# A change to a kernel

A Trainium2 kernel in raw Bass. Each change is traced through the code before it is run; then its result is given, and at the end why.

## The inputs

From the reference program:

~~~python
D_MODEL = 1024
BATCH = 1
SEQ = 256
DEPTH = 2
CONV_CH = 512
N_HEADS = 8
HEAD_DIM = 64
ATTN_CH = N_HEADS * HEAD_DIM
D_MIX = CONV_CH + ATTN_CH
D_IN = 2 * CONV_CH + 3 * ATTN_CH
CONV_K = 31
GRID_W = 64
WIN_R = 8
WIN_C = 16
Q_CB = 16
N_CB = GRID_W // Q_CB
BAND_C = Q_CB + WIN_C
D_FF = 2816
N_EXPERTS = 8
TOP_K = 2
D_FF_EXPERT = 3584
MOE_BLK = 128
N_DENSE = (DEPTH + 1) // 2
N_MOE = DEPTH // 2
D_PLE = 256
LN_EPS = 1e-5
DEEPNORM_ALPHA = (2.0 * DEPTH) ** 0.25
DEEPNORM_BETA = (8.0 * DEPTH) ** -0.25
CTX_LEN = 256
ATT_HEADS = 8
ATT_KV_HEADS = 2
ATT_HEAD_DIM = 64
ATT_WIDTH = ATT_HEADS * ATT_HEAD_DIM
KV_WIDTH = ATT_KV_HEADS * ATT_HEAD_DIM
WINDOW = 128
BLOCK = 128
ROPE_BASE = 10000.0
M_HEADS = 4
M_HEAD_DIM = 128
M_WIDTH = M_HEADS * M_HEAD_DIM
CONV_K_2 = 5
CHUNK = 128
N_DIR = 2
MIX_WIDTH = ATT_WIDTH + M_WIDTH
EPS = 1e-6
IN_COLS = 2 * ATT_WIDTH + 2 * KV_WIDTH + 5 * M_WIDTH + 2 * N_DIR * M_HEADS
_drawn_inputs = setup_inputs
def setup_inputs(seed=0):
    out = dict(first_inputs(seed))
    for name, value in second_inputs(seed + 1).items():
        if name != "x":
            out[name + "_2"] = value
    return out
def setup_inputs(seed=0):
    import zlib
    import numpy as np
    out = dict(_drawn_inputs(seed))
    spreads = {}
    factors = {'b_in': 4.811,
     'conv_b': 4.771,
     'conv_ln_g': 8.0,
     'conv_ln_b': 8.0,
     'rpb': 8.0,
     'ple_gate_b': 8.0,
     'b_ada_2': 5.401,
     'norm_g_2': 8.0,
     'conv_b_2': 176.654,
     'sink_2': 8.0,
     'head_g_2': 8.0,
     'final_g_2': 23.657}
    for name, (base, spread) in spreads.items():
        noise = np.random.default_rng([zlib.crc32(name.encode()), seed]).standard_normal(out[name].shape)
        drawn = base * np.exp(spread * noise) if base else spread * noise
        out[name] = __import__('jax').numpy.asarray(drawn.astype(out[name].dtype))
    for name, factor in factors.items():
        out[name] = (out[name] * factor).astype(out[name].dtype)
    return out
~~~

## The kernel

This version passes the check below. Parts that the changes do not touch are left out, as marked.

~~~python
from contextlib import ExitStack
import numpy as np
import concourse.bass as bass
from concourse import mybir
F32 = mybir.dt.float32
ALU = mybir.AluOpType
ACT = mybir.ActivationFunctionType
AX = mybir.AxisListType
P = 128
T = 256
TT = T // P
D = 1024
# ... lines 13 to 62 left out
NORMS = ["in", "conv0", "ln1_0", "ln2_0", "conv1", "ln1_1", "ln2_1", "rms0", "rms1", "final"]
OUTS = [n for n in NORMS if not n.startswith("conv")]
def moe_order():
    for n in range(STEPS + 1):
# ... lines 67 to 77 left out
        elif i == 1:
# ... lines 79 to 84 left out
def ring_places():
    places, had = [], {}
    for n in range(UNITS):
        if n < MOE_START:
            slot = n % SLOTS
        elif n < MOE_END:
# ... lines 91 to 123 left out
def const_columns():
    c = Columns()
    for name, n in (("ones", P), ("ident", P), ("zeros", P), ("tri_f", P), ("eps5", 1), ("eps6", 1), ("one", 1), ("fold", COL),
# ... lines 127 to 131 left out
PC, CN = param_columns(), const_columns()
def build(nc, weights, params, consts, x_t, ctx_t, p_t, rel, out):
    with ExitStack() as ctx:
        def sb(name, shape):
            return ctx.enter_context(nc.sbuf_tensor(name, shape, F32))
        ring = sb("ring", [P, SLOTS, UC])
        par = sb("par", [P, PC.n])
        con = sb("con", [P, CN.n])
# ... lines 140 to 144 left out
        ps = ctx.enter_context(nc.psum_tensor("ps", [P, 8, 512], F32))
# ... lines 146 to 158 left out
        cut = carver(small, 400)
# ... lines 160 to 169 left out
        cut = carver(work, WORK)
# ... lines 171 to 195 left out
        cut = carver(relb.rearrange("p a b c -> p (a b c)"), TT * HEADS * T)
        xg, little_y = cut(KC, SEL), cut(512)
        little_s, little_at = cut(2, COL), cut(2, COL)
        cut = carver(ple.rearrange("p a b -> p (a b)"), KC * T)
        sel_t, y_sb = cut(PAIRS + 1, T), cut(D)
        cut = carver(h_tok.rearrange("p a b -> p (a b)"), TT * D)
        pair_s, pair_a, pair_at, little_part = cut(2, GW), cut(2, GW), cut(2, GW), cut(512)
        cut = carver(work[:, GLU + 2 * UC:PROB - TT * HEADS * T], 1144)
        sel, gate_row = cut(TT, SEL), cut(T)
        cut = carver(work[:, TAIL:], WORK - TAIL)
# ... lines 206 to 210 left out
        cut = carver(work, WORK)
# ... lines 212 to 231 left out
        m_run, m_end, m_row, nm_row, c_max, a_max = (cut(8) for _ in range(6))
        ex, wt_pair = cut(4, 8), cut(2, 4, 8)
        den, rms_s, rms_i = cut(M_HEADS), cut(4 * M_HEADS), cut(4 * M_HEADS)
        cut = carver(work[:, pre_at:pre_at + 8 * 2 * SEG2], 8 * 2 * SEG2)
        amask, decay = cut(8, P), cut(8, P)
        num, first_inter_s = cut(M_HEADS, M_DH + 1), cut(M_HEADS, M_DH + 1)
        cut = carver(work[:, aq_at:aq_at + 2560], 2560)
# ... lines 239 to 263 left out
        bank_full = [ctx.enter_context(nc.semaphore(f"bank_full{i}")) for i in range(8)]
        block = ctx.enter_context(nc.Block())
        N_INPUTS, N_LATE = 3, 3
        RING = ring_places()
        placed = {}
        ident, ones, zeros = con[:, CN.all("ident")], con[:, CN.all("ones")], con[:, CN.all("zeros")]
        def up_sum(i, z=None):
            v = wsum[:, 1024 * i:1024 * i + 1024].rearrange("p (a b) -> p a b", b=2 * P)
            return v if z is None else v[:, :, z * P:z * P + P]
        def down_sum(g, i):
            at = 2048 * (g % 2) + 512 * i
            return wsum[:, at:at + 512]
        def normk(name):
            return NORMS.index(name) + 1
        def chunks_of(name):
            return CC if name.startswith("conv") else KC
        def before(name):
            return sum(chunks_of(n) for n in NORMS[:NORMS.index(name)])
        def outk(name, chunk=KC - 1):
            return OUTS.index(name) * KC + chunk + 1
        def source(name, c):
            if name.startswith("ln1"):
                return s["mix_added"], KC * int(name[-1]) + c + 1
            if name == "rms0":
                return s["norm_out"], outk("ln2_1", c)
            if name in ("rms1", "final"):
                return s["x_added"], KC * (name == "final") + c + 1
            return s["norm_src"], 1 + ["conv0", "ln2_0", "conv1", "ln2_1"].index(name)
        def att_pairs(l):
            return [(l, i, qt) for i in range(CC) for qt in range(4 if l == 0 else 2)]
        def att_rounds(l):
            return len(att_pairs(l)) + 4
        ATT = {it: n + 1 for n, it in enumerate(att_pairs(0) + att_pairs(1))}
        def share(n, rounds, total):
            return (n + 1) * total // rounds - n * total // rounds
        finished = {}
        SCAN_YIELDS, SCAN_START = 4 * 6, {0: 4, 1: 4}
        ORDER = ([2, 3, 0, 1], [3, 2, 1, 0])
        def step_no(l, j):
            return 4 * l + j + 1
        def scan_no(l, j, d):
            return 8 * l + 2 * j + d + 1
        def state_no(l, j, d):
            return 7 * l + 1 if j < 0 else 7 * l + 2 + 2 * j + d
        def key_no(l, j, d):
            return 6 * l + 2 * j + d + 1
        def has_rows(l, j, d):
            return l == 0 or ORDER[d][j] < TT
        DOWN_READ = {i: ("down_read", n + 1) for n, i in enumerate((6, 7, 5, 2, 4, 3))}
        DOWN_READ[1] = ("snap_out", 4 * UP_PAIRS + 1)
        ROW = {}
        for l in range(DEPTH):
            for j in range(4):
                for d in range(2):
                    if has_rows(l, j, d):
                        ROW[l, j, d] = len(ROW) + 1
        @block.tensor
        def _(eng):
            count = [0] * 8
            readers = [None] * 8
            unit_no = [0]
            release, held = [0], [0]
            def fill(key, bank, read_by):
                if readers[bank] is not None:
                    eng.wait_ge(*readers[bank])
                count[bank] += 1
                placed[key] = (bank, count[bank])
                readers[bank] = read_by
                return ps[:, bank, :]
            def next_unit(beside=False):
                slot, count, _ = RING[unit_no[0]]
                unit_no[0] += 1
                eng.wait_ge(weights_in[slot], 16 * count)
                if not beside:
                    release[0], held[0] = held[0], 0
                held[0] += 1
                return slot_view(slot)
            def mm(o, lhs, rhs, start, stop, **kw):
                ins = eng.matmul(o, lhs, rhs, start=start, stop=stop, **kw)
                if release[0]:
# ... lines 344 to 351 stand in the diff
                        if k > 1:
# ... lines 353 to 364 stand in the diff
                    eng.wait_ge(s["norm_out"], outk(fresh[0], c))
                    if fresh[0].startswith("rms"):
                        eng.wait_ge(s["norm_out_a"], KC * int(fresh[0][-1]) + c + 1)
                    if c == KC - 1:
                        fresh[0] = None
            def features(w, col, o, src, n, kc=KC, wide=GW):
                for c in range(kc):
                    if kc == KC:
                        chunk_ready(c)
                    last = mm(o, w[:, c * wide + col:c * wide + col + P], src[:, c, 0:n], c == 0, c == kc - 1)
                return last
            def tokens(w, cols, o, src, tile):
                for c in range(KC):
                    last = mm(o, src[:, c, tile * P:tile * P + P], w[:, c * GW:c * GW + cols],
                              c == 0, c == KC - 1)
                return last
            def block1_projection(l):
                fresh[0] = "in" if l == 0 else "ln2_0"
                for j in range(CC):
                    w = next_unit()
                    o = fill(("glu", l, j), j % 4, (s["glu_out"], CC * l + j + 1))
                    features(w, 0, o[:, 0:T], xc, T)
                    features(w, P, o[:, T:2 * T], xc, T).then_inc(bank_full[j % 4], 1)
                for j in range(CC):
                    w = next_unit()
                    o = fill(("qk", l, j), 4 + j % 4, (s["qk_out"], CC * l + j + 1))
                    features(w, 0, o[:, 0:T], xc, T)
                    features(w, P, o[:, T:2 * T], xc, T).then_inc(bank_full[4 + j % 4], 1)
                for j in range(2):
                    w = next_unit()
                    o = fill(("v", l, j), 4 + j, (s["v_out"], 2 * l + j + 1))
                    tokens(w, GW, o[:, 0:T], xc, 0)
                    tokens(w, GW, o[:, T:2 * T], xc, 1).then_inc(bank_full[4 + j], 1)
            def conditions(l):
                eng.wait_ge(s["cond_ready"], 1)
                mod_t = fill(("mod", l), 0, (s["mod_out"], l + 1))
                for u in range(UNITS_ADA + 1):
                    if u < UNITS_ADA:
                        w = next_unit()
                        o = fill(("row", l, u), 1, (s["cond_row"], UNITS_ADA * l + u + 1))
                        for c in range(KC):
                            at = 32 * (c % 4)
                            last = mm(o[at:at + 32, 0:GW], cond_s[:, c, :], w[:, c * GW:(c + 1) * GW],
                                      c < 4, c >= KC - 4)
                        last.then_inc(bank_full[1], 1)
                    if u >= 1:
                        eng.wait_ge(s["cond_row"], UNITS_ADA * l + u)
                        for half in range(2):
                            at = 2 * (2 * (u - 1) + half)
                            last = mm(mod_t[:, at:at + 2], cond_row[:, (u - 1) % 2, half * P:half * P + P],
                                      con[:, CN("fold", 0, 2)], True, True)
                    if u == UNITS_ADA:
                        last.then_inc(bank_full[0], 1)
                    yield
            def block1_attention(l, filler):
                eng.wait_ge(s["qk_out"], CC * (l + 1))
# ... lines 421 to 426 stand in the diff
                        for t in range(TT):
                            last = mm(o[:, t * T:(t + 1) * T], q1[p0:p0 + DH, i // 2, t * P:t * P + P],
                                      k1[p0:p0 + DH, i // 2, :], True, True)
                        last.then_inc(bank_full[b], 1)
                    if 2 <= i < HEADS + 2:
                        h = i - 2
                        b = 4 + h % 2
                        eng.wait_ge(s["nbr_prob"], HEADS * l + h + 1)
                        o = fill(("pt", l, h), b, (s["nbr_turned"], HEADS * l + h + 1))
                        for t in range(TT):
                            for kt in range(TT):
                                last = eng.transpose(o[:, kt * T + t * P:kt * T + t * P + P],
                                                     prob1[:, h % 3, t, kt * P:kt * P + P], ident)
                        last.then_inc(bank_full[b], 1)
                    if i >= 3:
                        h = i - 3
                        eng.wait_ge(s["nbr_turned"], HEADS * l + h + 1)
                        if h % 2 == 0:
                            o2 = fill(("o", l, h // 2), 6 + (h // 2) % 2, (s["nbr_out"], CC * l + h // 2 + 1))
                        for kt in range(TT):
                            last = mm(o2[DH * (h % 2):DH * (h % 2) + DH, 0:T],
                                      v1[:, kt, h * DH:h * DH + DH], pt1[:, h % 2, kt, :], kt == 0, kt == TT - 1)
                        if h % 2 == 1:
                            last.then_inc(bank_full[6 + (h // 2) % 2], 1)
            def block1_out(l):
                eng.wait_ge(s["conv_mixed"], CC * (l + 1))
                eng.wait_ge(s["nbr_out"], CC * (l + 1))
                for c in range(KC):
                    if c % 2 == 0:
                        w = next_unit()
                    b = 2 + c % 4
                    o = fill(("mix", l, c), b, (s["mix_biased"], KC * l + c + 1))
                    features(w, (c % 2) * P, o[:, 0:T], mix1, T).then_inc(bank_full[b], 1)
            def ple_products(l):
                eng.wait_ge(s["late_loaded"], 16 * N_LATE)
                w = next_unit()
                for c in range(KC):
                    if c % 2 == 0:
                        o = fill(("ple", l, c // 2), 2 + c // 2, (s["ple_copied"], 4 * l + c // 2 + 1))
                    last = features(w, c * P, o[:, (c % 2) * T:(c % 2) * T + T], p_sb[:, l], T, kc=2, wide=D)
                    if c % 2:
                        last.then_inc(bank_full[2 + c // 2], 1)
            def ple_gates(l):
                for c in range(KC):
                    if c % 2 == 0:
                        w = next_unit()
                    b = 4 + c % 4
                    o = fill(("pgate", l, c), b, (s["ple_gate"], KC * l + c + 1))
                    features(w, (c % 2) * P, o[:, 0:T], xc, T).then_inc(bank_full[b], 1)
            def router():
                o = fill(("logits",), 0, (s["logits_out"], 1))
                for t in range(TT):
                    for c in range(KC):
                        last = mm(o[:, t * 8:t * 8 + 8], xc[:, c, t * P:t * P + P],
                                  par[:, PC("w_router", c * EXPERTS, EXPERTS)], c == 0, c == KC - 1)
                last.then_inc(bank_full[0], 1)
            def places():
                eng.wait_ge(s["chosen_out"], 1)
                o = fill(("places",), 0, (s["places_out"], 1))
                mm(o[:, 0:8], con[:, CN.all("tri_f")], rank_t[:, 0, :], True, True)
                mm(o[:, 8:16], con[:, CN.all("tri_f")], rank_t[:, 1, :], True, False)
                mm(o[:, 8:16], ones, rank_t[:, 0, :], False, True)
                mm(o[:, 16:24], ones, rank_t[:, 0, :], True, False)
                mm(o[:, 16:24], ones, rank_t[:, 1, :], False, True).then_inc(bank_full[0], 1)
            def turn_tokens():
                for t in range(TT):
                    for half in range(2):
                        b = 2 * t + half
                        o = fill(("htok", t, half), b, (s["h_turned"], b + 1))
                        for c in range(4):
                            last = eng.transpose(o[:, c * P:c * P + P], xc[:, 4 * half + c, t * P:t * P + P], ident)
                        last.then_inc(bank_full[b], 1)
            def moe():
                G = GROUPS_EXPERT
                order = moe_order()
                def take(rank, unit, beside=False):
                    assert next(order) == (rank, unit)
                    return next_unit(beside)
                def gather():
                    eng.wait_ge(s["h_turned"], 4)
                    eng.wait_ge(s["moe_sel"], 1)
                    for c in range(KC):
                        o = fill(("xg", c), c, (s["xg_d"] if c % 2 else s["xg_a"], c // 2 + 1))
                        for t in range(TT):
                            last = mm(o[:, 0:SEL], h_tok[:, t, c * P:c * P + P], sel[:, t, :], t == 0, t == TT - 1)
# ... lines 512 to 522 left out
                    mm(o[:, 0:T], ones, gate_diag.rearrange("p a b -> p (a b)"), True, True).then_inc(bank_full[2], 1)
                    eng.wait_ge(s["xg_a"], KC // 2)
                    eng.wait_ge(s["xg_d"], KC // 2)
                def pair_up(n):
# ... lines 527 to 529 left out
                    for k in range(2):
                        w = [take(1 + pair, 3 * g + k)] * 3
                        w += [take(5 + pair, 3 * g + k, beside=True)]
                        for c in range(KC):
                            for q in range(4):
                                last = mm(o[COL * q:COL * q + COL, k * GW:(k + 1) * GW],
# ... lines 536 to 544 left out
                def pair_down(n):
# ... lines 546 to 552 left out
                    for half in range(2):
                        for k in range(2):
                            for q in range(4):
                                last = mm(ps[COL * q:COL * q + COL, half, :],
# ... lines 557 to 568 left out
                def first_down(c):
                    eng.wait_ge(s["first_act"], c + 1)
                    w = take(0, 3 * c + 2)
                    for part in range(4):
                        b = 5 + part % 2
                        o = fill(("first_y", c, part), b, (s["first_added"], 4 * c + part + 1))
                        for f in range(2):
                            for k in range(2):
                                at = k * D + (2 * part + f) * P
                                last = mm(o[:, f * T:f * T + T], w[:, at:at + P], act_sb[:, c % 2, k, :], k == 0, k == 1)
                        last.then_inc(bank_full[b], 1)
                def little_up(c):
                    o = fill(("little_h", c), 7, (s["little_copied"], c + 1))
                    for k in range(2):
                        w = take(4, 3 * c + k)
                        for f in range(KC):
                            q = f % 4
                            last = mm(o[COL * q:COL * q + COL, k * GW:(k + 1) * GW], xg[:, f, PAIRS * P:SEL],
                                      w[:, f * GW:(f + 1) * GW], f < 4, f >= 4)
                    last.then_inc(bank_full[7], 1)
                def little_fold(c):
                    eng.wait_ge(s["little_copied"], c + 1)
                    o = fill(("little_ht", c), 7, (s["little_act"], c + 1))
                    for j in range(4):
                        last = mm(o[:, j * COL:j * COL + COL], little_part[:, j * P:j * P + P],
                                  con[:, CN.all("fold")], True, True)
                    last.then_inc(bank_full[7], 1)
                def little_down(c):
# ... lines 597 to 599 left out
                    for q in range(4):
                        half, k = divmod(q, 2)
                        at = k * D + half * 512
                        last = mm(o[COL * q:COL * q + COL, :], little_at[:, k, :], w[:, at:at + 512], True, True)
                    last.then_inc(bank_full[7], 1)
                def scatter(pair):
# ... lines 606 to 608 left out
                    for part in range(4):
                        b = (5, 6, 2, 3)[part] if final else 5 + part % 2
                        o = fill(("scatter", pair, part), b, (s["scattered"], 4 * pair + part + 1))
                        for f in range(2):
                            c = 2 * part + f
                            last = mm(o[:, f * T:f * T + T], y_sb[:, c * P:c * P + P], sel_t[:, pair, :], True, not final)
                            if final:
                                own = slice(64 * (c // 4), 64 * (c // 4) + 64)
                                last = mm(o[:, f * T:f * T + T], little_y[own, (c % 4) * P:(c % 4) * P + P],
# ... lines 618 to 620 left out
                for n in range(STEPS + 1):
# ... lines 622 to 631 left out
                    elif i == 1:
# ... lines 633 to 642 left out
                assert next(order, None) is None
                is_over = eng.value_load(crowded[0:1, EXPERTS:EXPERTS + 1], min_val=0, max_val=1)
                with eng.If(is_over != 0):
                    for r in readers:
                        eng.wait_ge(*r)
                    with eng.Fori(0, EXPERTS - 1) as it:
                        eng.wait_ge(s["late_gates"], it + 1)
                        eng.matmul(ps[:, 6, 0:T], ones, gate_diag.rearrange("p a b -> p (a b)"), start=True, stop=True)\
                            .then_inc(s["late_row"], 1)
                        for g in range(G):
                            for k in range(2):
                                eng.wait_ge(late_in[k], 16 * G * it + 16 * (g + 1))
                                for half in range(2):
                                    for c in range(KC):
                                        at = c * GW + half * P
                                        last = eng.matmul(ps[:, 4 + half, k * T:k * T + T], extra[k][:, at:at + P],
# ... lines 659 to 664 left out
                            for k in range(2):
                                for f in range(KC):
                                    at = k * D + f * P
                                    last = eng.matmul(ps[:, f // 2, (f % 2) * T:(f % 2) * T + T], extra[2][:, at:at + P],
# ... lines 669 to 671 left out
                for b in range(8):
                    readers[b] = source("ln2_1", 0)
            def up_pair(n):
                w = [next_unit(), next_unit(beside=True)]
                bx, by, bz = (1, 2, 3) if n % 2 else (6, 7, 0)
                def product(o, weights, tokens, start):
                    for z in range(2):
                        for c in range(4):
                            last = mm(o[:, z * P:z * P + P], weights(z, c), tokens(c), start and z == 0 and c == 0,
# ... lines 681 to 709 left out
            def ffn():
# ... lines 711 to 713 left out
                bank = {1: 4, 2: 5, 5: 1, 6: 2, 7: 3, 4: 0, 3: 6}
                for g in range(G):
# ... lines 716 to 718 left out
                    def product(i, weights, tokens):
                        if g == 0:
                            name, k = DOWN_READ[i]
                            fill(("down", i), bank[i], (s[name], k))
                        for m in range(4):
                            last = mm(ps[:, bank[i], m * P:m * P + P], weights[:, m * P:m * P + P], tokens,
                                      g == 0 and m == 0, g == G - 1, skip_group_check=True)
                        if g == G - 1:
                            last.then_inc(bank_full[bank[i]], 1)
# ... lines 728 to 757 left out
            def block2_first(l):
                n_q = 2 * T if l == 0 else T
                fresh[0] = f"rms{l}"
# ... lines 761 to 770 left out
                for c in range(CC + 1):
# ... lines 772 to 775 left out
                    mm(o[:, 0:T], con[:, CN.all("rot")], src, True, True).then_inc(bank_full[b], 1)
# ... lines 777 to 782 left out
            def pieces(key, o, lhs, rhs, bank):
                n = o.shape[-1]
                for c in range(KC):
                    last = mm(o, lhs(c), rhs(c), c == 0, c == KC - 1)
                    if c == KC - 1:
                        last.then_inc(bank_full[bank], 1)
# ... lines 789 to 791 left out
            def feature_pieces(key, w, at, o, n, bank):
                return pieces(key, o[:, 0:n], lambda c: w[:, c * GW + at:c * GW + at + P], lambda c: xn[:, c, 0:n],
                              bank)
            def token_pieces(key, w, t, o, bank):
                return pieces(key, o[:, 0:GW], lambda c: xn[:, c, t * P:t * P + P], lambda c: w[:, c * GW:(c + 1) * GW],
                              bank)
# ... lines 798 to 823 left out
            def block2_attention(l):
# ... lines 825 to 827 left out
                for n in range(att_rounds(l)):
# ... lines 829 to 838 left out
                    if n < len(items):
                        _, i, qt = items[n]
# ... lines 841 to 844 left out
                        for half in range(2):
                            p0 = DH * half
                            o = fill(("as",) + items[n] + (half,), 3 + half, read_by)
                            mm(o[:, cols], aq[p0:p0 + DH, i, qt * P:qt * P + P], ak[p0:p0 + DH, keys], True, True)\
                                .then_inc(bank_full[3 + half], 1)
                    if 3 <= n < len(items) + 3:
                        _, i, qt = items[n - 3]
# ... lines 852 to 857 left out
                        for kt in range(kts):
                            vt = kt if qt < TT else TT + kt
                            for half in range(2):
                                at = (2 * (k % 2) + half) * 2 * T + kt * P
                                last = mm(o2[DH * half:DH * half + DH, qt * P:qt * P + P],
# ... lines 863 to 867 left out
            def attention_beside_projections(l):
# ... lines 869 to 871 left out
                for n in range(rounds):
                    now[0] = n
                    next(attention)
                    for _ in range(share(n, rounds, total)):
                        next(rest)
                assert next(attention, "ended") == "ended" and next(rest, "ended") == "ended"
            def gate_sums(l):
                eng.wait_ge(s["lf_out"], l + 1)
                o = fill(("cum", l), 2, (s["cum_out"], l + 1))
                mm(o[:, 0:16], con[:, CN.all("tri_f")], lf[:, :, 0:4], True, True)
                mm(o[:, 16:32], con[:, CN.all("tri_b")], lf[:, :, 4:8], True, True)
                mm(o[:, 32:64], ones, lf[:, :, :].rearrange("p a b -> p (a b)"), True, True)\
                    .then_inc(bank_full[2], 1)
            def mlstm(l):
                def decay_rows(j, d):
                    o = fill(("arow", l, j, d), 0, (s["row_masked"], scan_no(l, j, d)))
                    for h in range(M_HEADS):
                        own = cum_a[:, ORDER[d][j], 4 * d + h:4 * d + h + 1].broadcast_to([P, P])
                        last = mm(o[:, h * P:h * P + P], own, ident, True, True)
                    last.then_inc(bank_full[0], 1)
                def inter(j, d):
                    t = ORDER[d][j]
                    eng.wait_ge(s["state_out"], state_no(l, j - 1, d))
                    for half in range(2):
                        o = fill(("inter", l, j, d, half), 5 + half, (s["inter_scaled"], ROW[l, j, d]))
                        for h in range(2):
                            last = mm(o[:, h * 129:h * 129 + 129], cqk[:, 2 * half + h, t * P:t * P + P],
                                      state[:, 4 * d + 2 * half + h, :], True, True)
                        last.then_inc(bank_full[5 + half], 1)
                def intra(j, d):
                    t = ORDER[d][j]
                    eng.wait_ge(s["qk_turned"], ROW[l, j, d])
                    for half in range(2):
                        o = fill(("intra", l, j, d, half), 5 + half, (s["mh_num"], ROW[l, j, d]))
                        for h in range(2):
                            last = mm(o[:, h * 129:h * 129 + 129], wqk_t[d][:, 2 * half + h, :],
                                      mv[:, t, 2 * half + h, :], True, True)
                        last.then_inc(bank_full[5 + half], 1)
                def state_change(j, d):
                    t = ORDER[d][j]
                    eng.wait_ge(s["keys_weighted"], key_no(l, j, d))
                    for half in range(2):
                        o = fill(("ds", l, j, d, half), 1 + half, (s["state_out"], state_no(l, j, d)))
                        for h in range(2):
                            last = mm(o[:, h * 129:h * 129 + 129], kw[d][:, 2 * half + h, :],
                                      mv[:, t, 2 * half + h, :], True, True)
                        last.then_inc(bank_full[1 + half], 1)
                def scores(j, d):
                    tok = slice(ORDER[d][j] * P, ORDER[d][j] * P + P)
                    o = fill(("sc", l, j, d), 3 + d, (s["qk_weighted"], ROW[l, j, d]))
                    for h in range(M_HEADS):
                        last = mm(o[:, h * P:h * P + P], cqk[:, h, tok], cqk[:, M_HEADS + h, tok], True, True)
# ... lines 924 to 971 left out
            def mlstm_beside_projections(l):
# ... lines 973 to 976 left out
                for _ in range(SCAN_START[l]):
                    next(rest)
                for n in range(SCAN_YIELDS):
                    now[0] = n
                    next(scan)
                    for _ in range(share(n, SCAN_YIELDS, total)):
# ... lines 983 to 991 left out
            def out_half(l, w, c, o, half):
                n = 2 * T if l == 0 else T
                for k in range(CC * half, CC * half + CC):
                    last = mm(o[:, 0:n], w[:, k * GW + (c % 2) * P:k * GW + (c % 2) * P + P], mix2[k][:, 0:n],
# ... lines 996 to 1023 left out
            for l in range(DEPTH):
                block1_projection(l)
                filler = conditions(l)
                for _ in range(3):
                    next(filler)
                norm(f"conv{l}", conv_acc, CC, T, bank=2)
                block1_attention(l, filler)
                for _ in filler:
# ... lines 1032 to 1046 left out
            for l in range(DEPTH):
                norm(f"rms{l}", xc, KC, 2 * T, centred=False)
# ... lines 1049 to 1056 left out
        def tile(eng, *key):
            b, n = placed[key]
            eng.wait_ge(bank_full[b], n)
            return ps[:, b, :]
        @block.sync
        def _(eng):
            eng.dma_start(con[:, 0:CN.early], consts[:, 0:CN.early]).then_inc(s["inputs_loaded"], 16)
            eng.dma_start(xc[:, :, 0:T], x_t).then_inc(s["inputs_loaded"], 16)
            eng.dma_start(par[:, :], params).then_inc(s["inputs_loaded"], 16)
            def load(n, unit):
                slot, _, before = RING[n]
# ... lines 1068 to 1083 left out
        def _(eng):
            eng.wait_ge(s["late_loaded"], 16 * N_LATE)
            for l in range(DEPTH):
# ... lines 1087 to 1093 left out
                for t in range(TT):
                    mask = con[:, CN("nbr_mask", t * T, T)].unsqueeze(1).broadcast_to([P, HEADS, T])
                    eng.tensor_tensor(relb[:, t], relb[:, t], mask, ALU.add).then_inc(s["rel_ready"], 1)
        @block.scalar
        def _(eng):
            def norm(name, chunks, n, centred=True, src=None):
# ... lines 1100 to 1110 left out
                eng.activation(o[:, 0:n], v[:, 0:n], ACT.Sqrt, bias=con[:, CN(eps)], scale=1.0 / (chunks * P))\
# ... lines 1112 to 1117 left out
            def modulate(l):
                eng.wait_ge(s["coef_out"], l + 1)
                for c in range(KC):
                    eng.wait_ge(s["norm_scaled"], before(f"rms{l}") + c + 1)
# ... lines 1122 to 1136 left out
            def conv_silu(l):
                for j in range(CC):
                    eng.wait_ge(s["norm_scaled"], before(f"conv{l}") + j + 1)
# ... lines 1140 to 1185 left out
            def moe():
# ... lines 1187 to 1197 left out
                for n in range(STEPS + 1):
# ... lines 1199 to 1209 left out
                    elif i == 1:
                        o = tile(eng, "little_h", c)
                        eng.activation(little_part, o, ACT.Copy).then_inc(s["little_copied"], 1)
                    elif i == 2:
# ... lines 1214 to 1220 left out
                with eng.If(is_over != 0):
                    with eng.Fori(0, EXPERTS - 1) as it:
# ... lines 1223 to 1225 left out
                        eng.activation(gate_row, ps[:, 6, 0:T], ACT.Copy).then_inc(s["late_row_out"], 1)
                        for g in range(G):
# ... lines 1228 to 1231 left out
                            eng.activation(silu_sb[:, 0], ps[:, 4:6, 0:T], ACT.Silu).then_inc(s["late_silu"], 1)
# ... lines 1233 to 1262 left out
            def block2_first(l):
# ... lines 1264 to 1277 left out
                eng.activation(labs, labs, ACT.Ln, bias=con[:, CN("one")]).then_inc(s["lf_ln"], 1)
# ... lines 1279 to 1308 left out
            def copies_until(copies, waiting, n):
                while waiting[0] is not None and finished[waiting[0]] < n:
                    waiting[0] = next(copies, None)
            def block2_attention(l):
                items = att_pairs(l)
                for n in range(att_rounds(l)):
# ... lines 1315 to 1323 left out
                    if n < len(items):
                        _, i, qt = items[n]
# ... lines 1326 to 1414 left out
            def mlstm_std(l):
# ... lines 1416 to 1418 left out
                eng.activation(rms_i[:, 0:n], rms_s[:, 0:n], ACT.Sqrt, bias=con[:, CN("eps6")], scale=1.0 / M_DH)\
                    .then_inc(s["mh_std"], 1)
            eng.wait_ge(s["inputs_loaded"], 16 * N_INPUTS)
            eng.dma_start(con[:, CN.early:], consts[:, CN.early:]).then_inc(s["late_loaded"], 16)
# ... lines 1423 to 1428 left out
            for l in range(DEPTH):
                block1_projection(l)
                filler = conditions(l)
                for _ in range(3):
                    next(filler)
                norm(f"conv{l}", CC, T)
                conv_silu(l)
                block1_attention(l, filler)
                for _ in filler:
# ... lines 1438 to 1450 left out
            for l in range(DEPTH):
                norm(f"rms{l}", KC, 2 * T, centred=False, src=xc)
# ... lines 1453 to 1459 left out
        def _(eng):
# ... lines 1461 to 1468 left out
            def norm(name, src, chunks, n, gain, centred=True, dst=None):
# ... lines 1470 to 1481 left out
                to = cen if centred else (xn if dst is None else dst)
                for c in range(chunks + 1):
# ... lines 1484 to 1486 left out
                    if c >= 1 and gain is not None:
# ... lines 1488 to 1506 left out
            def conv(l):
# ... lines 1508 to 1526 left out
                eng.wait_ge(*source(f"conv{l}", 0))
# ... lines 1528 to 1567 left out
            def routing():
# ... lines 1569 to 1575 left out
                before = con[:, CN.all("before")].rearrange("p (a b) -> p a b", b=8)
# ... lines 1577 to 1602 left out
            def by_tokens():
                first = con[:, CN.all("before")].rearrange("p (a b) -> p a b", b=8)
                more, equal = spread[:, 0], spread[:, 1]
                other, own = counts.unsqueeze(1).broadcast_to([P, 8, 8]), counts.unsqueeze(2).broadcast_to([P, 8, 8])
                eng.tensor_copy(by_expert[:, 4], con[:, CN.all("bases")])
# ... lines 1608 to 1612 left out
                link(eng.tensor_tensor(one_hot, place_of.unsqueeze(1).broadcast_to([P, 8, 8]),
                                       con[:, CN("slot", 0, 8)].unsqueeze(2).broadcast_to([P, 8, 8]), ALU.is_equal))
# ... lines 1615 to 1618 left out
            def choose():
                iota = con[:, CN.all("slot")]
# ... lines 1621 to 1644 left out
            def leftovers():
                capacity = con[:, CN.all("capacity")]
# ... lines 1647 to 1652 left out
            def moe():
# ... lines 1654 to 1664 left out
                for n in range(STEPS + 1):
# ... lines 1666 to 1688 left out
                    elif i == 1:
# ... lines 1690 to 1712 left out
                with eng.If(is_over != 0):
                    eng.sem_inc(s["late_down"], 1)
                    eng.sem_inc(s["late_added"], 4)
                    with eng.Fori(0, EXPERTS - 1) as it:
# ... lines 1717 to 1720 left out
                        for g in range(G):
# ... lines 1722 to 1725 left out
                            eng.tensor_tensor(act_sb[:, 0], v, ps[:, 4:6, T:2 * T], ALU.mult).then_inc(s["late_act"], 1)
                        eng.wait_ge(s["late_down"], G * it + (G + 1))
                        for b in range(4):
                            add(ps[:, b, :], b).then_inc(s["late_added"], 1)
# ... lines 1730 to 1747 left out
            def ffn():
# ... lines 1749 to 1763 left out
                def unit(number):
                    slot, count, _ = RING[number]
# ... lines 1766 to 1859 left out
                def bank(i):
# ... lines 1861 to 1864 left out
                eng.tensor_tensor(u2, bank(6), p1, ALU.add).then_inc(s["down_read"], 1)
                eng.wait_ge(s["down_read"], 1)
                eng.tensor_tensor(r12, r12, u2, ALU.add).then_inc(s["res_added"], 1)
                eng.tensor_tensor(u3, bank(7), u2, ALU.add).then_inc(s["down_read"], 1)
# ... lines 1869 to 1872 left out
                eng.tensor_tensor(r22, bank(5), r22, ALU.add).then_inc(s["res_added"], 1)
                eng.wait_ge(s["res_added"], 2)
                eng.tensor_tensor(r12, bank(5), r12, ALU.add).then_inc(s["down_read"], 1)
                eng.tensor_tensor(r11, bank(2), r11, ALU.add).then_inc(s["down_read"], 1)
                eng.wait_ge(s["res_added"], 4)
                eng.tensor_tensor(r21, bank(4), r21, ALU.add).then_inc(s["down_read"], 1)
                eng.wait_ge(s["down_read"], 3)
                eng.tensor_tensor(r12, bank(3), r12, ALU.add).then_inc(s["down_read"], 1)
# ... lines 1881 to 1935 left out
            def rope(l):
                for c in range(CC + 1):
                    o = tile(eng, "rope", l, c)
                    v = aq[:, c, 0:T] if c < CC else ak[:, 0:T]
                    link(eng.tensor_tensor(rope_t, o[:, 0:T], con[:, CN.all("sin")], ALU.mult))
                    link(eng.tensor_tensor(v, v, con[:, CN.all("cos")], ALU.mult))
# ... lines 1942 to 1958 left out
            def mlstm(l):
                SC = M_DH ** -0.5
                def statistics(j):
                    ts = [ORDER[d][j] for d in range(2)]
                    for d in range(2):
# ... lines 1964 to 1966 left out
                        eng.tensor_tensor(amask[:, n, :], arow, rows(con[:, CN.all("mask_b" if d else "mask_f")], 4),
# ... lines 1968 to 2010 left out
                def output(j, d):
# ... lines 2012 to 2016 left out
                    eng.tensor_tensor(num.rearrange("p (a b) c -> p a (b c)", b=2), ps[:, 5:7, 0:258],
# ... lines 2018 to 2073 left out
            def block2_attention(l):
# ... lines 2075 to 2078 left out
                for n in range(att_rounds(l)):
# ... lines 2080 to 2090 left out
                    if n < len(items):
                        _, i, qt = items[n]
# ... lines 2093 to 2098 left out
                        if qt < TT:
                            at = 2 * (k % 2) * 2 * T
                            pr = prob2_flat[:, at:at + 4 * T].rearrange("p (a b) -> p a b", b=2 * T)
                            eng.tensor_tensor(pr, ps[:, 3:5, :], rows(con[:, CN("win_mask", qt * 2 * T, 2 * T)], 2),
# ... lines 2103 to 2105 left out
                        else:
                            eng.tensor_reduce(rmax[:, k % 4, :], ps[:, 3:5, 0:T], AX.X, ALU.max, negate=True)\
# ... lines 2108 to 2117 left out
            def attention_beside_conv(l):
                attention, conv = block2_attention(l), conv2(l)
                waiting = next(conv)
                for n in range(att_rounds(l)):
                    next(attention)
                    for _ in range(2):
                        if waiting is not None and (waiting[0] == "more" or finished[waiting] + 2 <= n):
                            waiting = next(conv, None)
                for _ in conv:
# ... lines 2127 to 2146 left out
            for l in range(DEPTH):
                block1_projection(l)
                conv(l)
                values(l)
                norm(f"conv{l}", conv_acc, CC, T, None)
# ... lines 2152 to 2169 left out
            for l in range(DEPTH):
                coefficients(l)
                zero_margins()
                norm(f"rms{l}", xc, KC, 2 * T, modulate(l), centred=False)
# ... lines 2174 to 2183 left out
def weight_units(a):
# ... lines 2185 to 2228 left out
    for l in range(DEPTH):
        w = a["w_in_2"][l]
        seen = {}
        for name in UNITS_IN2:
# ... lines 2233 to 2236 left out
            elif name == "ak":
                columns(w, [(at["ak"], at["ak"] + P)])
            elif name in ("aq", "az"):
# ... lines 2240 to 2271 left out
def const_tile():
# ... lines 2273 to 2275 left out
    t[:, CN.all("ones")] = 1
# ... lines 2277 to 2339 left out
~~~

## The check

Each version is built for the chip and then run in the instruction-level simulator with its race detector on. The run must end, and the outputs must be finite and agree with the reference within bounds. A version can fail by a data race, a semaphore race, a deadlock, NaN or inf, wrong values, a read of memory that it has not written, or a refusal by the build. The simulator fills memory that was never written with NaN and refuses most reads of bytes that still belong to an earlier tile.

## Change 1, to the kernel above

~~~diff
--- before.py
+++ after.py
@@ -344,8 +344,14 @@
                     ins.then_inc(s["weights_used"], int(release[0]))
                     release[0] = 0
                 return ins
+            def spin(n, bank=7):
+                fill(("spin", len(placed)), bank, None)
+                for _ in range(n):
+                    mm(ps[:, bank, :], ones, con[:, 0:512], True, True)
             def norm(name, src, chunks, n, centred=True, bank=0):
                 k, base = normk(name), before(name)
+                if name.startswith("conv"):
+                    spin(6, 6)
                 if centred:
                     o = fill(("mean", name), bank, (s["norm_centered"], base + chunks))
                     for c in range(chunks):
@@ -353,12 +359,18 @@
                             eng.wait_ge(*source(name, c))
                         last = mm(o[:, 0:n], ones, src[:, c, 0:n], c == 0, c == chunks - 1)
                     last.then_inc(bank_full[bank], 1)
+                    if name.startswith("ln"):
+                        spin(1)
                 o = fill(("var", name), bank + 1, (s["norm_std"], k))
                 b = sq if centred else sq2
                 for c in range(chunks):
                     eng.wait_ge(s["norm_squared"], base + c + 1)
                     last = mm(o[:, 0:n], ones, b[:, c, 0:n], c == 0, c == chunks - 1)
                 last.then_inc(bank_full[bank + 1], 1)
+                if name == "in" or name.startswith("ln2") or name.startswith("rms"):
+                    spin(4)
+                elif name == "ln1_1":
+                    spin(8)
             fresh = [None]
             def chunk_ready(c):
                 if fresh[0] is not None:
@@ -421,6 +433,8 @@
                 eng.wait_ge(s["v_out"], 2 * (l + 1))
                 for i in range(HEADS + 3):
                     next(filler, None)
+                    if i:
+                        spin(1, 1)
                     if i < HEADS:
                         b, p0 = 2 + i % 2, DH * (i % 2)
                         o = fill(("s", l, i), b, (s["nbr_scored"], HEADS * l + i + 1))
~~~

### Trace

1. The diff, hunk by hunk.
 - New helper `spin(n, bank=7)`: `fill(("spin", len(placed)), bank, None)`, then n matmuls of `ones` by `con[:, 0:512]` into the whole of `ps[:, bank, :]`.
 - `norm` on the tensor queue: `spin(6, 6)` at the start for "conv" names.
 - After the mean of "ln" names: `spin(1)` in bank 7.
 - After the variance: `spin(4)` for "in", "ln2", "rms", and `spin(8)` for "ln1_1", all in bank 7.
 - `block1_attention`: `spin(1, 1)` at each i from 1 to HEADS + 2, in bank 1.
 Semaphores involved are `bank_full[1]`, `bank_full[6]`, `bank_full[7]`, the reader semaphores, and `weights_used` through `mm`.

2. Shape and legality of the matmul. `ones` is [128,128] in SBUF, and the moving operand is [128,512] fp32. The output is 512 fp32, exactly one 2 KiB bank, which the Trainium skill's PSUM page gives as the limit for one matmul. `start=True, stop=True` on each one. Nothing here is refused.

3. Are the bytes of `con[:, 0:512]` written when first read? `const_columns` begins with "ones", "ident", "zeros", "tri_f", P columns each, so 0..511. The early DMA writes `con[:, 0:CN.early]`. The column after them is eps5, which the scalar norm uses as a bias. The position of `CN.early` and the tensor queue's wait on `inputs_loaded` are in left-out lines. The first spin comes after the "in" mean and variance matmuls, which read `ones` from the same early DMA. The printed lines show no fault.

4. Does a spin write over a tile that is still being read? `fill` runs `if readers[bank] is not None: eng.wait_ge(*readers[bank])` before the matmuls. For `spin(6, 6)` at conv0 the last printed tenant of bank 6 is ("qk", 0, 2), with reader `(s["qk_out"], 3)`, so the spin waits for that value. For `spin(1, 1)` the preceding `next(filler, None)` may have filled ("row", l, u), with reader `cond_row`; the spin waits for that too. Overwriting is therefore ordered.

5. After a spin `readers[bank]` is None, so the next fill waits for nothing. Can its matmul then collide with a reader? The earlier reader has already been waited for by the spin on this same queue, and no engine reads the spin's output. Matmuls start and complete in program order according to the skill's TensorE page. Closed.

6. Could None break the build at `for r in readers: eng.wait_ge(*r)` inside the MoE branch? Before it, `gather` fills every bank: `o = fill(("xg", c), c, (...))` for c in 0..7, each with a real reader. No printed spin lies inside `moe`. Closed.

7. Could a spin release weights too soon? `mm` attaches `weights_used` when `release[0]` is nonzero. That is set in `next_unit`, and the printed users of a unit issue their own matmul straight after, so the increment is taken before a spin is reached. The release refers to earlier units, whose matmuls precede on the queue. Nothing wrong.

8. What does the spin do to the bank counter? `fill` executes `count[bank] += 1` and records `placed[key] = (bank, count[bank])`. Printed ordinary fills are paired with one `.then_inc(bank_full[bank], 1)` on their last matmul, for instance "glu", "qk", "v", "mean", "var", "row", "s", "pt", "o", "mix". "mod" gets its one at `u == UNITS_ADA`, and "down" at `g == G - 1`. In `spin` the loop is only `mm(ps[:, bank, :], ones, con[:, 0:512], True, True)`. There is no `then_inc(bank_full[bank], 1)`, and `mm` itself adds only to `weights_used`. Does some other line make up the missing increment?

9. Run it by hand on bank 7 from the start.
 - norm("in"): mean in bank 0 and variance in bank 1 by the default `bank=0`. The name is not "ln", so no middle spin. At the end `name == "in"`, hence `spin(4)`: count[7] goes from 0 to 1, while `bank_full[7]` stays 0.
 - `block1_projection(0)`: the glu units use banks 0..3. Banks 0 and 1 have count and semaphore in step.
 - qk, j = 0, 1, 2: banks 4, 5, 6, count 1 and semaphore 1 each. Their readers can pass.
 - qk, j = 3: bank 4 + 3 = 7. `fill` makes count[7] = 2 and records ("qk", 0, 3) -> (7, 2). The last `features` matmul increments `bank_full[7]` from 0 to 1.
 - The reader goes through `tile`: `b, n = placed[key]`, `eng.wait_ge(bank_full[b], n)`, so it waits for `bank_full[7] >= 2`. The semaphore holds 1.

10. Can a later tenant of bank 7 raise it to 2? The next printed fill of bank 7 is ("o", 0, 1) in `block1_attention`, whose `fill` waits for the reader of ("qk", 0, 3), `(s["qk_out"], 4)`. Before that, `block1_attention` begins with `eng.wait_ge(s["qk_out"], CC * (l + 1))`, which is 4 for l = 0. `qk_out` reaches 4 only after the fourth qk tile has been read, and that read waits for `bank_full[7] >= 2`. The cycle is closed: TensorE waits on `qk_out`, the reader waits on `bank_full[7]`, and only TensorE increments `bank_full[7]`.

11. The remaining places have the same defect. `spin(6, 6)` at conv0 makes count[6] one too high, so ("o", 0, 0) would be awaited at 3 with only 2 increments. Each `spin(1, 1)` shifts bank 1, so the next "row" tile would be awaited above its value, and TensorE then waits on `cond_row`. The middle and last spins would shift bank 7 further. None of these is reached past the first stop. They make waits too strict, never too loose, so they create no race.

12. Weighing. Operands, bank ownership and reading of constants hold in the printed lines. The one fault is the unpaired count, which is the same on every schedule and is met in the first projection of layer 0, before any output is written. The forecast is that the fourth qk tile's reader waits for ever on `bank_full[7]`, and TensorE stops at `qk_out`.

Verdict before the run: it deadlocks (chance of passing: 3 in 100).

### Result

The version deadlocked.

~~~text
DeadlockException: Deadlock detected!
simulate(): machine quiescent with 61 timeline(s) still parked — deadlock:
  core 0 I-11047: parked on SemWait { wait: SyncWait { sync_type: semaphore, id: 100, ant_name: Some("weights_used"), wait_mode: sem_ge_imm, wait_value: Some(11), wait_reg: None }, receive_overhead_ns: 0 }
  core 0 I-14053: parked on SemWait { wait: SyncWait { sync_type: semaphore, id: 123, ant_name: Some("nbr_scored"), wait_mode: sem_ge_imm, wait_value: Some(8), wait_reg: None }, receive_overhead_ns: 8 }
  core 0 I-14106: parked on SemWait { wait: SyncWait { sync_type: semaphore, id: 243, ant_name: Some("bank_full7"), wait_mode: sem_ge_imm, wait_value: Some(2), wait_reg: None }, receive_overhead_ns: 8 }
[cut]
~~~

## Trying a fix

Steps 8 to 10 found this fault: `spin(4)` after the "in" norm raises `count[7]` without raising `bank_full[7]`. That is the `bank_full7` wait with `wait_value: Some(2)` for ("qk", 0, 3). Each spin must supply its own increment, as step 11's banks 1 and 6 also need.

~~~diff
--- before.py
+++ after.py
@@ -348,5 +348,6 @@
                 fill(("spin", len(placed)), bank, None)
                 for _ in range(n):
-                    mm(ps[:, bank, :], ones, con[:, 0:512], True, True)
+                    last = mm(ps[:, bank, :], ones, con[:, 0:512], True, True)
+                last.then_inc(bank_full[bank], 1)
             def norm(name, src, chunks, n, centred=True, bank=0):
                 k, base = normk(name), before(name)
~~~

Every `spin` now pairs one count with one increment, so `bank_full[7]` reaches 2 when ("qk", 0, 3) is finished. Spin increments precede the next tile's on the same queue, and `fill` has already waited for the former reader. The remaining risk is `spin(1, 1)`: it waits for `cond_row` earlier than before, and the copying engine's order there is left out. The same hidden order matters little for banks 6 and 7, so passing is likely. Chance of passing: 86 in 100.

The patched version passed the check.

The run confirms that the paired increments let the program end with accepted outputs; the patched version was not run on a chip. The patch cures the fault and gives up no spin. "Each spin must supply its own increment" is too strong: a `spin` that left both `count[bank]` and `bank_full[bank]` alone would also keep the numbers in step. The feared `cond_row` order, a guess at left-out lines, did not stop this run.

## Why change 1 failed

A tile's number in `count[bank]` has to equal the increments that `bank_full[bank]` will have had when that tile is finished. The rule comes from `fill` and `tile` together. Before the change, each `fill` group that is printed whole ended in one `then_inc`, which kept the two in step. A chip would hang too: the code itself makes the wait unsatisfiable, and the Trainium skill's page on debugging hangs names such waits as a cause.

The trace in hindsight. The verdict before the run was right, by the right cause. Steps 8 and 9 decided it.

Step 10 is false in "TensorE waits on `qk_out`", and step 12 repeats it with "TensorE stops at `qk_out`". Three `next(filler)` calls of `conditions(0)` come before `block1_attention`. The ten projection units and the first condition unit bring `weights_used` to 10, since each unit's first matmul releases the unit before it. The parked wait for 11 shows that the second condition unit's first matmul never ran. TensorE likely stopped at that unit's "row" fill, on `cond_row` 1.

The call of norm "in" and the qk reader's engine are in left-out lines; the message's value 2 supports the call. The patched version keeps every spin and still sets `readers[bank]` to None, so its pass bears out steps 3 to 5 in the simulator. It mends the miscounts of step 11 at the same place.

To carry over. When filler work is added through a helper that numbers bank tenants, check that each call is paired with one increment of that bank's semaphore, or that the helper leaves both the number and the semaphore alone. To name where the producer stops, walk its queue in program order through the generator calls in between.
